# A change to a kernel

A Trainium2 kernel in Tile for eight cores. Each change is traced through the code before it is run; then its result is given, and at the end why.

## The inputs

From the reference program:

~~~python
D_MODEL = 1024
BATCH = 1
SEQ = 512
DEPTH = 1
HEAD_DIM = 64
RWKV_HEADS = 8
RWKV_WIDTH = RWKV_HEADS * HEAD_DIM
ATT_Q_HEADS = 8
ATT_KV_HEADS = 2
ATT_GROUP = ATT_Q_HEADS // ATT_KV_HEADS
ATT_WIDTH = ATT_Q_HEADS * HEAD_DIM
KV_WIDTH = ATT_KV_HEADS * HEAD_DIM
WINDOW = 128
BLOCK = 128
DECAY_LORA = 32
ICLR_LORA = 32
GATE_LORA = 96
D_FF = 2816
N_BRANCH = 2
RMS_EPS = 1e-6
GN_EPS = 64e-5
RWKV_COLS = 3 * RWKV_WIDTH + DECAY_LORA + ICLR_LORA + GATE_LORA
ATT_COLS = ATT_WIDTH + 2 * KV_WIDTH
GATE_COLS = N_BRANCH * D_MODEL
IN_COLS = RWKV_COLS + ATT_COLS + GATE_COLS
kernel_name = "rwkv7_swa_sink_macaron_hybrid"
_first_inputs = setup_float32
_narrow_inputs = setup_float32
~~~

The reference program's inputs, by name, type and shape, before any split over the cores:

~~~text
x: bfloat16 [1, 512, 1024]
ffn1_norm: bfloat16 [1, 1024]
ffn1_w_gate: bfloat16 [1, 1024, 2816]
ffn1_w_up: bfloat16 [1, 1024, 2816]
ffn1_w_down: bfloat16 [1, 2816, 1024]
mix_norm: bfloat16 [1, 1024]
w_in: bfloat16 [1, 1024, 4512]
rwkv_mu: bfloat16 [1, 1696]
rwkv_w0: bfloat16 [1, 512]
rwkv_w_lora_up: bfloat16 [1, 32, 512]
rwkv_a0: bfloat16 [1, 512]
rwkv_a_lora_up: bfloat16 [1, 32, 512]
rwkv_g_lora_up: bfloat16 [1, 96, 512]
rwkv_k_k: bfloat16 [1, 512]
rwkv_k_a: bfloat16 [1, 512]
rwkv_r_k: bfloat16 [1, 8, 64]
rwkv_ln_w: bfloat16 [1, 512]
rwkv_ln_b: bfloat16 [1, 512]
attn_q_norm: bfloat16 [1, 64]
attn_k_norm: bfloat16 [1, 64]
attn_sinks: bfloat16 [1, 8]
w_branch_rwkv: bfloat16 [1, 512, 1024]
w_branch_attn: bfloat16 [1, 512, 1024]
w_out: bfloat16 [1, 1024, 1024]
ffn2_norm: bfloat16 [1, 1024]
ffn2_w_gate: bfloat16 [1, 1024, 2816]
ffn2_w_up: bfloat16 [1, 1024, 2816]
ffn2_w_down: bfloat16 [1, 2816, 1024]
final_norm: bfloat16 [1, 1024]
~~~

## The kernel

This version passes the check below. Parts that the changes do not touch are left out, as marked.

~~~python
import contextlib
from concourse import mybir, bass
RG = [list(range(8))]
BF = mybir.dt.bfloat16
F32 = mybir.dt.float32
U16 = mybir.dt.uint16
ACT = mybir.ActivationFunctionType
OP = mybir.AluOpType
AX = mybir.AxisListType
EXP_SET = "exp_and_others"
D, T, FF, NW = 1024, 512, 352, 800
MT = [(0, 128), (128, 128), (256, 96)]
# ... lines 13 to 25 left out
def kernel(tc, ins, outs):
    nc = tc.nc
    mm = nc.tensor.matmul
    act = nc.scalar.activation
    V, G = nc.vector, nc.gpsimd
    with tc.sbuf_pool(name="sb", bufs=1) as sb, tc.sbuf_pool(name="tmp", bufs=2) as tp, tc.psum_pool(
        name="psb", bufs=6
    ) as ppb, tc.psum_pool(name="psa", bufs=2) as ppa:
        def bank(name, dt=F32, tag="b"):
            pool = ppb if tag == "b" else ppa
            return pool.tile([128, 512] if dt == F32 else [128, 1024], dt, name=name, tag=tag)
# ... lines 37 to 49 left out
        ident = const_mask("ident", [128, 128], BF, [([[-1, 128]], OP.is_equal, 0, 1)])
        ones = sb.tile([128, 128], BF, name="ones")
# ... lines 52 to 58 left out
        mhalf = sb.tile([128, 8], F32, name="mhalf")
        V.memset(mhalf[:], -0.5)
        identf = sb.tile([128, 128], F32, name="identf")
# ... lines 62 to 67 left out
        def load_ffn(f, after=None):
            ds = []
            for nm in ("gate", "up"):
                t = sb.tile([128, 8, FF], BF, name=f"{f}{nm}", tag=f"w{nm}")
                src = ins[f"{f}_w_{nm}"][0].rearrange("(k p) f -> p k f", p=128)
# ... lines 73 to 90 left out
        xo = sb.tile([64, D], BF, name="xo")
        nc.sync.dma_start(xo[:], ins["x"][0, bass.ds(pid * 64, 64), :])
        win = sb.tile([128, 8, NW], BF, name="win")
# ... lines 94 to 97 left out
        brow = sb.tile([1, 768], BF, name="brow")
# ... lines 99 to 116 left out
        nc.sync.dma_start(win[:, :, 352:416], wsrc[:, :, bass.ds(pid * 64 + 1696, 64)])
        kvh = nc.sync.snap(pid // 4)
        nc.sync.dma_start(win[:, :, 416:480], wsrc[:, :, bass.ds(kvh * 64 + 2208, 64)])
        nc.sync.dma_start(win[:, :, 480:544], wsrc[:, :, bass.ds(kvh * 64 + 2336, 64)])
        for j in range(2):
            nc.sync.dma_start(
                win[:, :, 544 + j * 128 : 672 + j * 128], wsrc[:, :, bass.ds(pid * 128 + 2464 + j * 1024, 128)]
            )
        frow = sb.tile([1, D], BF, name="frow")
        nc.sync.dma_start(frow[:], ins["final_norm"][0:1, :])
# ... lines 127 to 131 left out
        G.tensor_tensor(dsh[:], dsh[:], ident[:], OP.subtract)
        amask = sb.tile([128, 256], F32, name="amask")
        G.memset(amask[:], 0.0)
        G.affine_select(out=amask[:], in_=amask[:], pattern=[[1, 256]], compare_op=OP.is_gt, fill=-1e30, base=0, channel_multiplier=-1)
        G.affine_select(out=amask[:], in_=amask[:], pattern=[[-1, 256]], compare_op=OP.is_ge, fill=-1e30, base=128, channel_multiplier=1)
        sel = sb.tile([128, 4, 64], BF, name="sel")
        G.memset(sel[:], 0.0)
        pw_out = {}
        for n in ("LakT", "AT0", "A0", "MrbT", "MrkT"):
            pw_out[n] = sb.tile([128, 4, 128], BF, name=n)
            G.memset(pw_out[n][:], 0.0)
        def bc(ap, n=4):
            return ap.unsqueeze(1).to_broadcast([ap.shape[0], n, ap.shape[1]])
        E_ = mybir.EngineType
# ... lines 146 to 151 stand in the diff
                n_ = src.shape[-1]
                mm(wu[:, 0:n_], lhsT=ident[:], rhs=src, start=True, stop=True, skip_group_check=True)
        wu0 = bank("wu0", tag="a")
        for _ in range(8):
            mm(wu0[:], lhsT=ones[:], rhs=onew[:], start=True, stop=True, skip_group_check=True)
        cols = sb.tile([128, 32], F32, name="cols")
        rt_ps = bank("rt_ps", BF, "a")
        nc.tensor.transpose(rt_ps[:, 0:8], rows[0:8, :], ident[0:8, 0:8])
        V.tensor_copy(cols[:, 0:8], rt_ps[:, 0:8])
# ... lines 161 to 163 left out
        for i in range(4):
            junk = tp.tile([128, D], BF, name="junk", tag="j2")
            act(junk[:], xt[i][:], ACT.Square, accum_out=ss1[:, i : i + 1])
            for k in range(8):
                nc.tensor.transpose(
                    xps[k // 2][:, (k % 2) * 512 + i * 128 : (k % 2) * 512 + i * 128 + 128],
                    xt[i][:, k * 128 : k * 128 + 128],
                    ident[:],
                )
# ... lines 173 to 186 stand in the diff
            for i in range(4):
                V.tensor_scalar(dg1[:, i, :], identf[:], rs1[:, i : i + 1], None, OP.mult)
# ... lines 189 to 202 stand in the diff
                    if nm == "gate":
                        tg = sb.tile([128, T], F32, name="tg", tag=f"ft{mi}")
                        V.tensor_tensor(tg[0:mn, :], p[0:mn, :], rb[0:mn, :], OP.mult)
                        act(tg[0:mn, :], tg[0:mn, :], ACT.Silu)
                        V.scalar_tensor_tensor(tg[0:mn, :], tg[0:mn, :], 0.5, rb[0:mn, :], OP.mult, OP.mult)
# ... lines 208 to 295 stand in the diff
                hb[:].rearrange("p t k -> p k t"), pv,
                cols[:, gcol + half * 4 : gcol + half * 4 + 4].unsqueeze(2).to_broadcast([128, 4, 64]), OP.mult,
# ... lines 298 to 316 stand in the diff
            dg = sb.tile([64, 64], F32, name="dg")
            V.tensor_scalar(dg[:], identf[0:64, 0:64], rs[:], None, OP.mult)
            pr_ = bank("prb2", tag="a")
            mm(pr_[:, 0:64], lhsT=onef[0:64, :], rhs=dg[:], start=True, stop=True)
# ... lines 321 to 343 stand in the diff
            return ev1[k // 4][:, i * 128 : i * 128 + 128, k % 4]
        def hall(k):
            return ev1[k // 4][:, :, k % 4]
        def t4(name, dt=BF):
            return sb.tile([128, 4, 64], dt, name=name)
        def b4(ap):
            return ap.unsqueeze(2).to_broadcast([128, 4, 64])
        def flat(t):
            return t[:].rearrange("p a b -> p (a b)")
# ... lines 353 to 364 stand in the diff
        gths = [sb.tile([128, T], F32, name=f"gth{j}", tag=f"ft{j}") for j in range(2)]
        def gate_act(j):
            act(gths[j][:], gths[j][:], ACT.Tanh, scale=0.5)
# ... lines 368 to 385 stand in the diff
        V.memset(lt[64:65, :], 1.0)
        V.memset(shp1[:, 0:1], 0.0)
        V.tensor_tensor(shp1[:, 1 : T + 1], pl1[0:64, :], rbf[0:64, :], OP.mult)
        rt = sb.tile([128, 4], F32, name="rt")
# ... lines 390 to 405 stand in the diff
        for i in range(4):
            mm(pza[:, i * 128 : i * 128 + 128], lhsT=lt[:, i * 128 : i * 128 + 128], rhs=wza[:], start=(i == 0), stop=(i == 3))
        pgt = [bank("pgt0", tag="a"), None]
        gate_mm(pgt[0], 0, range(4))
        pds = []
        for j in range(2):
            pd_ = bank("pds")
            pds.append(pd_)
            mm(pd_[:, 0:384], lhsT=dsh[:], rhs=pm_[:, 2 * j : 2 * j + 2, :].rearrange("p a b -> p (a b)"), start=True, stop=False)
            if j == 0:
                mm(pd_[:, 192:384], lhsT=esh[:], rhs=pm_[:, 0, :], start=False, stop=True)
            else:
# ... lines 418 to 423 stand in the diff
        aa = t4("aa", F32)
        V.tensor_scalar(aa[:], th[:, :, 64:128], 1.0, 0.5, OP.add, OP.mult)
        lwf = flat(lw)
        pc1 = bank("pc1")
# ... lines 428 to 431 left out
        mm(pc2[0:64, 256:512], lhsT=ones[:, 0:64], rhs=lwf, start=True, stop=True)
# ... lines 433 to 435 left out
        for j in range(2):
            V.tensor_tensor(
                rkv[:, 2 * j : 2 * j + 2, :], rkv[:, 2 * j : 2 * j + 2, :], pds[j][:, 0:384].rearrange("p (a b) -> p a b", a=2), OP.add
            )
        r_, k_, v_ = rkv[:, :, 0:64], rkv[:, :, 64:128], rkv[:, :, 128:192]
        kkr = t4("kkr", F32)
        V.tensor_tensor(kkr[:], k_, bc(KK), OP.mult)
        E2 = sb.tile([128, 2, 4, 64], BF, name="E2")
        act(E2[:].rearrange("p c a b -> p (c a b)"), pc1[:], ACT.Exp)
        kq = t4("kq", F32)
        act(kq[:], kkr[:], ACT.Square)
        En = t4("En")
        act(flat(En), pc1[:, 256:512], ACT.Exp, scale=-1.0)
        Er = t4("Er")
        act(flat(Er), pc2[:, 0:256], ACT.Exp)
# ... lines 451 to 504 left out
        def pair_mask(p, mask, name):
            o = pw_out[name]
            V.copy_predicated(o[:], bc(mask[:].bitcast(U16)), p[:].rearrange("p (a b) -> p a b", a=4))
# ... lines 508 to 513 left out
        act(gths[1][:], pgt[1][:], ACT.Copy)
        gate_act(0)
        G.tensor_tensor(gths[1][:], gths[1][:], rbf, OP.mult)
# ... lines 517 to 522 left out
        shp2 = sb.tile([96, T + 1], F32, name="shp2")
        sho2 = sb.tile([96, T], F32, name="sho2", tag="x2")
        G.memset(shp2[:, 0:1], 0.0)
        act(shp2[:, 1 : T + 1], pl2[0:96, :], ACT.Copy)
        G.tensor_tensor(shp2[:, 1 : T + 1], shp2[:, 1 : T + 1], rbf[0:96, :], OP.mult)
        pqk = [None, None]
        def qk_mm(j, part=None):
            if not part:
                pqk[j] = bank(f"pqk{j}", tag="a")
            for ii in range(2) if part is None else (part,):
                for k in range(8):
                    mm(
# ... lines 535 to 541 stand in the diff
                i = 2 * j + ii
                act(vb[:, i, :], pqk[j][:, ii * 192 + 128 : ii * 192 + 192], ACT.Copy, scale=rt[:, i : i + 1])
        def qk_red(j):
            V.tensor_reduce(qf[:, 2 * j : 2 * j + 2, :], qsq[j][:].rearrange("p a (c b) -> p a c b", c=2), AX.X, OP.add)
        rt2 = rt[:].unsqueeze(2).to_broadcast([128, 4, 2])
        def qk_norm():
            V.tensor_tensor(qf[:], qf[:], rt2, OP.mult)
            V.tensor_tensor(qf[:], qf[:], rt2, OP.mult)
            V.tensor_scalar(qf[:], qf[:], 1.0 / 64, 1e-6, OP.mult, OP.add)
            G.tensor_tensor(qf[:].rearrange("p a c -> p (a c)"), qf[:].rearrange("p a c -> p (a c)"), mhalf[:, 0:8], OP.pow)
            G.tensor_tensor(qf[:], qf[:], rt2, OP.mult)
        def qk_scale(j):
            for ii in range(2):
                for c in range(2):
                    i = 2 * j + ii
                    V.scalar_tensor_tensor(
                        qb[:, i, c, :], pqk[j][:, ii * 192 + c * 64 : ii * 192 + c * 64 + 64], qf[:, i, c : c + 1],
                        bcv[:, 384 + c * 64 : 448 + c * 64], OP.mult, OP.mult,
                    )
        qkT = sb.tile([64, 2, T], BF, name="qkT", tag="x3")
        def qk_transpose(c):
            pqt = bank("pqt", BF, "a")
# ... lines 564 to 570 stand in the diff
            pscs[j] = psc
            for ii in range(2):
                i = 2 * j + ii
                if i == 0:
                    mm(psc[:, 128:256], lhsT=qkT[:, 0, 0:128], rhs=qkT[:, 1, 0:128], start=True, stop=True)
                else:
                    mm(
                        psc[:, ii * 256 : ii * 256 + 256], lhsT=qkT[:, 0, i * 128 : i * 128 + 128],
                        rhs=qkT[:, 1, i * 128 - 128 : i * 128 + 128], start=True, stop=True,
                    )
# ... lines 581 to 604 stand in the diff
            V.reciprocal(den[:], den[:])
            for i in range(4):
                V.tensor_scalar(pr[:, i, :], pr[:, i, :], den[:, i : i + 1], None, OP.mult)
        prT = sb.tile([128, 4, 2, 128], BF, name="prT", tag="recv1")
        yA = sb.tile([128, 8, 64], BF, name="yA")
        def attend():
            ppt = bank("ppt", BF, "a")
            for i in range(4):
                for c in range(2):
                    if i or c:
                        nc.tensor.transpose(
                            ppt[:, i * 256 + c * 128 : i * 256 + c * 128 + 128], pr[:, i, c * 128 : c * 128 + 128], ident[:]
                        )
            act(prT[:].rearrange("p a c b -> p (a c b)")[:, 128:1024], ppt[:, 128:1024], ACT.Copy)
            po = bank("po", tag="a")
            first = True
            for i in range(4):
                for c in range(2):
                    if i == 0 and c == 0:
                        continue
                    mm(
                        po[64:128, i * 128 : i * 128 + 128], lhsT=vb[:, i - 1 + c, :], rhs=prT[:, i, c, :],
                        start=first, stop=(i == 3 and c == 1),
                    )
                    first = False
            act(yA[64:128].rearrange("p a b -> p (a b)"), po[64:128, :], ACT.Copy)
# ... lines 631 to 633 left out
        a2a(0, gall[:].rearrange("p r j t -> p r (j t)"), gsrc[:].rearrange("p s j t -> p s (j t)"))
        X = sb.tile([128, 4, 128], BF, name="X")
        st = []
        for s in range(2):
            px = bank(f"px{s}")
            pxv = px[:, 0:256].rearrange("p (a b) -> p a b", a=2)
            mm(pxv[:, :, 0:64], lhsT=ident[:], rhs=TR1[:, 2 * s : 2 * s + 2, 0:64], start=True, stop=True, skip_group_check=True)
            for ii in range(2):
                i = 2 * s + ii
                mm(pxv[:, ii, 64:128], lhsT=LakT[:, i, :], rhs=vc[:, i, :], start=False, stop=True, skip_group_check=True)
            st.append([px, pxv, AT[:, 2 * s : 2 * s + 2, :], A[:, 2 * s : 2 * s + 2, :]])
        def cp(eng, o, i):
            if eng == "a":
                act(o, i, ACT.Copy)
            else:
                V.tensor_copy(o, i)
        yR = sb.tile([64, 8, 64], BF, name="yR")
        sgb = sb.tile([96, T], BF, name="sgb")
        Bh, Kh = t4("Bh"), t4("Kh")
        dP = sb.tile([64, 2, 64], F32, name="dP")
        gt, gl, rkk, qv = t4("gt", F32), t4("gl", F32), t4("rkk", F32), t4("qv", F32)
# ... lines 655 to 682 stand in the diff
                act(sho2[:], shp2[:, 0:T], ACT.Copy, scale=cols[0:96, 25:26])
                G.tensor_tensor(Kh[:], k2[:], Er[:], OP.mult)
                G.tensor_tensor(Bh[:], bbr[:], Er[:], OP.mult)
                G.tensor_tensor(Bh[:], Bh[:], b4(kin[:]), OP.mult)
            elif lev == 1:
                qk_mm(1, 1)
                V.scalar_tensor_tensor(sho2[:], shp2[:, 1 : T + 1], icol[0:96, 1:2], sho2[:], OP.mult, OP.add)
                G.tensor_tensor(rkk[:], r_, k2[:], OP.mult)
                G.tensor_tensor(rkk[:], rkk[:], bc(RK), OP.mult)
            elif lev == 2:
                qk_sq(1)
                act(sho2[:], sho2[:], ACT.Tanh, scale=0.5)
                qk_red(1)
                qk_norm()
                V.tensor_reduce(bon[:], rkk[:], AX.X, OP.add)
                G.tensor_scalar(sgb[:], sho2[:], 1.0, 0.5, OP.add, OP.mult)
            elif lev == 3:
                G.tensor_tensor(dP[:], Pc[:], bc(ident[0:64, 0:64], 2), OP.mult)
                G.tensor_tensor(qv[:], v_, b4(bon[:]), OP.mult)
                G.tensor_tensor(qv[:], qv[:], bc(bcl[:, 64:128]), OP.add)
            elif lev == 4:
# ... lines 704 to 707 left out
                act(flat(gt), pg_[:, 0:256], ACT.Copy)
                G.tensor_tensor(gl[:], gt[:], bc(bcl[:, 0:64]), OP.mult)
                G.tensor_tensor(qv[:], qv[:], gt[:], OP.mult)
            elif lev == 5:
# ... lines 712 to 732 left out
        S = sb.tile([64, 3, 64], F32, name="S")
# ... lines 734 to 749 left out
        for i in range(4):
            y = pY[:, i * 64 : i * 64 + 64]
            mm(y, lhsT=MrkT[:, i, :], rhs=vc[:, i, :], start=(i == 0), stop=True, skip_group_check=True)
            mm(y, lhsT=MrbT[:, i, :], rhs=Z(i), start=False, stop=True, skip_group_check=True)
        state(2)
        scores(0)
        for i in range(1, 4):
            mm(
                pY[:, i * 64 : i * 64 + 64], lhsT=QT[:, i, :], rhs=Sb[:, i - 1, :],
                start=False, stop=True, skip_group_check=True,
# ... lines 760 to 764 left out
        act(ysq[:], pYv, ACT.Square)
        yss = sb.tile([128, 4], F32, name="yss")
        V.tensor_reduce(yss[:], ysq[:], AX.X, OP.add)
        V.tensor_scalar(yss[:], yss[:], 1.0 / 64, 64e-5, OP.mult, OP.add)
        yrs = sb.tile([128, 4], F32, name="yrs")
        G.tensor_tensor(yrs[:], yss[:], mhalf[:, 0:4], OP.pow)
# ... lines 771 to 774 left out
        yo = t4("yo")
        V.tensor_tensor(yo[:], yg[:], qv[:], OP.add)
        row_max()
        pyt = bank("pyt", BF)
        for i in range(4):
            nc.tensor.transpose(pyt[0:64, i * 128 : i * 128 + 128], yo[:, i, :], ident[:])
# ... lines 781 to 791 stand in the diff
        wo = sb.tile([128, 8, D], BF, name="wo")
        late(nc.sync.dma_start(wo[:], ins["w_out"][0].rearrange("(k p) d -> p k d", p=128)), gate_inst)
        load_ffn("ffn2", gate_inst)
# ... lines 795 to 801 stand in the diff
            for dt in dts:
                for r in range(8):
                    mm(
                        p[:, (dt - d0) * 64 : (dt - d0) * 64 + 64], lhsT=wb[wsl, r, dt * 128 : dt * 128 + 128], rhs=yt[wsl, r, :],
                        start=(dt == d0 and r == 0), stop=True, skip_group_check=True,
                    )
        def gated(p, j, half, name, c0=None):
            c0 = half * 256 if c0 is None else c0
            m = sb.tile([128, 4, 64], BF, name=f"{name}{half}")
            V.tensor_tensor(
                m[:], p[:, c0 : c0 + 256].rearrange("p (k t) -> p k t", k=4),
                gall[:, half * 4 : half * 4 + 4, j, :], OP.mult,
            )
            return m
        def proj_out(ms, ks, dts):
            for k in ks:
                for dt in dts:
                    mm(
                        ps2[dt // 4][:, dt % 4 * 64 : dt % 4 * 64 + 64], lhsT=wo[:, k, dt * 128 : dt * 128 + 128], rhs=ms[k // 4][:, k % 4, :],
                        start=False, stop=True, skip_group_check=True,
                    )
        branch(pR, slice(0, 64), yRll, range(8))
        mR = [gated(pR, 0, h, "mR") for h in range(2)]
        proj_out(mR, range(8), range(8))
        mA = []
        for h in range(2):
            branch(pA[h], slice(64, 128), yAll, range(4 * h, 4 * h + 4), 4 * h)
            mA.append(gated(pA[h], 1, h, "mA", 0))
# ... lines 830 to 876 stand in the diff
~~~

## The check

Each version is built for the chip and then run in the instruction-level simulator with its race detector on. The run must end, and the outputs must be finite and agree with the reference within bounds. A version can fail by a data race, a semaphore race, a deadlock, NaN or inf, wrong values, a read of memory that it has not written, or a refusal by the build. The simulator fills memory that was never written with NaN and refuses most reads of bytes that still belong to an earlier tile. Tile gives a tile its slot at its first write; tiles of one tag take their slots in the order in which the code first writes them, while other ready work may be reordered; a deadlock over slots is found when the kernel is built.

## Change 1, to the kernel above

~~~diff
--- before.py
+++ after.py
@@ -146,6 +146,12 @@
         order = tc.manual_schedule(engines={E_.PE, E_.Activation, E_.DVE, E_.Pool})
         order.__enter__()
         selb = sb.tile([128, 16], F32, name="selb")
+        V.tensor_reduce(selb[:], ident[:].rearrange("p (r q) -> p q r", r=8), AX.X, OP.add)
+        for i in range(4):
+            V.tensor_copy(sel[:, i, i * 16 : i * 16 + 16], selb[:])
+        pairm = sb.tile([128, 2, 64], F32, name="pairm")
+        for h in range(2):
+            V.tensor_tensor(pairm[:, h, :], identf[:, 0:64], identf[:, 64:128], OP.add)
         def warm(src, n):
             wu = bank("wu", tag="a")
             for _ in range(n):
@@ -173,14 +179,14 @@
         rs1 = sb.tile([128, 4], F32, name="rs1")
         V.tensor_scalar(ss1[:], ss1[:], 1.0 / D, 1e-6, OP.mult, OP.add)
         G.tensor_tensor(rs1[:], ss1[:], mhalf[:, 0:4], OP.pow)
-        xn = sb.tile([128, 8, T], BF, name="xn", tag="xn")
+        xn = [sb.tile([128, 4, T], BF, name=f"xn{h}", tag=f"xe{h}") for h in range(2)]
         for k in range(8):
             src = xps[k // 2][:, (k % 2) * 512 : (k % 2) * 512 + 512]
             if k % 2 == 1:
-                act(xn[:, k, :], src, ACT.Copy, scale=cols[:, k : k + 1])
+                act(xn[k // 4][:, k % 4, :], src, ACT.Copy, scale=cols[:, k : k + 1])
             else:
-                V.tensor_scalar(xn[:, k, :], src, cols[:, k : k + 1], None, OP.mult)
-        rb1 = sb.tile([128, T], F32, name="rb1", tag="rb")
+                V.tensor_scalar(xn[k // 4][:, k % 4, :], src, cols[:, k : k + 1], None, OP.mult)
+        rb1 = sb.tile([128, T], F32, name="rb1")
         def make_rb1():
             dg1 = sb.tile([128, 4, 128], F32, name="dg1", tag="f2a")
             prb = bank("prb", tag="a")
@@ -189,14 +195,25 @@
                 mm(prb[:, i * 128 : i * 128 + 128], lhsT=onef[:], rhs=dg1[:, i, :], start=(i == 0), stop=(i == 3))
             act(rb1[:], prb[:], ACT.Copy)
         hs_last = [None]
-        def ffn(f, rhs, rb, recv, first=None, tok=False):
+        def ffn(f, rhs, rb, recv, cc, first=None, khalf=False):
             ps_, hs, sgs = {}, [], []
+            for mi in range(3):
+                ps_["gate", mi] = bank(f"pgate{mi}")
+            for ks in (range(4), range(4, 8)) if khalf else ():
+                for mi, (m0, mn) in enumerate(MT):
+                    for k in ks:
+                        mm(
+                            ps_["gate", mi][0:mn, :], lhsT=w[f + "gate"][:, k, m0 : m0 + mn], rhs=rhs(k),
+                            start=(k == 0), stop=(k == 7),
+                        )
             for nm in ("gate", "up"):
                 for mi, (m0, mn) in enumerate(MT):
-                    p = bank(f"p{nm}{mi}")
-                    ps_[nm, mi] = p
-                    for k in range(8):
-                        mm(p[0:mn, :], lhsT=w[f + nm][:, k, m0 : m0 + mn], rhs=rhs(k), start=(k == 0), stop=(k == 7))
+                    if nm == "up":
+                        ps_[nm, mi] = bank(f"p{nm}{mi}")
+                    p = ps_[nm, mi]
+                    if nm == "up" or not khalf:
+                        for k in range(8):
+                            mm(p[0:mn, :], lhsT=w[f + nm][:, k, m0 : m0 + mn], rhs=rhs(k), start=(k == 0), stop=(k == 7))
                     if first is not None:
                         first()
                         first = None
@@ -208,88 +225,62 @@
                         sgs.append(tg)
                     else:
                         h = sb.tile([128, T], BF, name=f"ffh{mi}")
-                        if tok:
-                            V.tensor_tensor(
-                                h[0:mn, :].rearrange("p (i s q) -> p s i q", i=4, s=8),
-                                sgs[mi][0:mn, :].rearrange("p (s i q) -> p s i q", i=4, s=8),
-                                p[0:mn, :].rearrange("p (s i q) -> p s i q", i=4, s=8), OP.mult,
-                            )
-                        else:
-                            V.tensor_tensor(h[0:mn, :], sgs[mi][0:mn, :], p[0:mn, :], OP.mult)
+                        V.tensor_tensor(
+                            h[0:mn, :].rearrange("p (i s q) -> p s i q", i=4, s=8),
+                            sgs[mi][0:mn, :].rearrange("p (s i q) -> p s i q", i=4, s=8),
+                            p[0:mn, :].rearrange("p (s i q) -> p s i q", i=4, s=8), OP.mult,
+                        )
                         hs.append(h)
                         hs_last[0] = hs[0]
-            with tc.collective(replica_groups=RG, shared_outs=[recv[0][:], recv[1][:]], sems=2) as cc:
-                for half in range(2):
-                    part = sb.tile([128, 8, 4, 64], BF, name=f"part{half}")
-                    for q in range(4):
-                        dt = half * 4 + q
-                        pd = bank("pd", tag="ab"[dt % 2])
+            for q in range(4):
+                part = sb.tile([128, 4, 256], BF, name=f"part{q}")
+                for a in range(2):
+                    pd = bank("pd", tag="ab"[a])
+                    for ii in range(2):
+                        i = 2 * a + ii
                         for mi, (m0, mn) in enumerate(MT):
-                            if tok:
-                                lhsT = hs[mi][0:mn, q * 128 : q * 128 + 128]
-                                rhs_ = w[f + "down"][0:mn, mi, half * 512 : half * 512 + 512]
-                            else:
-                                lhsT = w[f + "down"][0:mn, mi, dt * 128 : dt * 128 + 128]
-                                rhs_ = hs[mi][0:mn, :]
-                            mm(pd[:], lhsT=lhsT, rhs=rhs_, start=(mi == 0), stop=(mi == 2))
-                        if tok:
-                            dst, srcv = part[:].rearrange("p s q t -> p (s q t)")[:, q * 512 : q * 512 + 512], pd[:]
-                        else:
-                            dst, srcv = part[:, :, q, :], pd[:].rearrange("p (s t) -> p s t", s=8)
-                        if q % 2 == 0:
-                            act(dst, srcv, ACT.Copy)
-                        else:
-                            V.tensor_copy(dst, srcv)
-                    if tok:
-                        inc = cc.remote_dma_broadcast_einops(
-                            recv[half][:].rearrange("p i d -> p (i d)"), part[:].rearrange("p s q t -> p (s q t)"),
-                            remote_sem=cc.sems[half], rearrange="R (S q) F -> S (R q) F",
-                        )
+                            mm(
+                                pd[:, ii * 256 : ii * 256 + 256], lhsT=hs[mi][0:mn, i * 128 : i * 128 + 128],
+                                rhs=w[f + "down"][0:mn, mi, q * 256 : q * 256 + 256], start=(mi == 0), stop=(mi == 2),
+                            )
+                    dst = part[:, 2 * a : 2 * a + 2, :].rearrange("p i d -> p (i d)")
+                    if a == 0:
+                        V.tensor_copy(dst, pd[:])
                     else:
-                        inc = cc.remote_dma_broadcast_einops(
-                            recv[half][:].rearrange("p r q t -> p r (q t)"), part[:].rearrange("p s q t -> p s (q t)"),
-                            remote_sem=cc.sems[half], rearrange="R P S F -> S P R F",
-                        )
-                    cc.wait_inc(cc.sems[half], inc, acquire=[recv[half][:]])
-        recv = [sb.tile([128, 8, 4, 64], BF, name=f"recv{h}", tag=f"recv{h}") for h in range(2)]
-        ffn("ffn1", lambda k: xn[:, k, :], rb1, recv, make_rb1)
+                        act(dst, pd[:], ACT.Copy)
+                inc = cc.remote_dma_broadcast_einops(
+                    recv[q][:].rearrange("p i d -> p (i d)"), part[:].rearrange("p i d -> p (i d)"),
+                    remote_sem=cc.sems[q], rearrange="R (S q) F -> S (R q) F",
+                )
+                cc.wait_inc(cc.sems[q], inc, acquire=[recv[q][:]])
+        def new_recv(n):
+            return [sb.tile([128, 4, 256], BF, name=f"recv{n}{q}", tag=f"recv{q}") for q in range(4)]
+        def new_every(n):
+            return (
+                [sb.tile([128, T, 4], BF, name=f"ev{n}{h}", tag=f"ev{h}" if n == 1 else f"xe{h}") for h in range(2)],
+                sb.tile([128, 8, 64], F32, name=f"rb{n}"),
+            )
+        recv = new_recv(1)
+        ev1, rbm = new_every(1)
+        c1s = contextlib.ExitStack()
+        c1 = c1s.enter_context(
+            tc.collective(replica_groups=RG, shared_outs=[t[:] for t in (*recv, *ev1, rbm)], sems=7)
+        )
+        ffn("ffn1", lambda k: xn[k // 4][:, k % 4, :], rb1, recv, c1, make_rb1)
         rt_ps2 = bank("rt_ps2", BF, "a")
         nc.tensor.transpose(rt_ps2[:, 0:32], rows[:], ident[0:32, 0:32])
         V.tensor_copy(cols[:, 8:32], rt_ps2[:, 8:32])
         icol = sb.tile([128, 2], F32, name="icol")
         V.tensor_scalar(icol[:], cols[:, 24:26], -1.0, 1.0, OP.mult, OP.add)
         nc.scalar.preload_act_table_set(EXP_SET)
-        V.tensor_reduce(selb[:], ident[:].rearrange("p (r q) -> p q r", r=8), AX.X, OP.add)
-        for i in range(4):
-            V.tensor_copy(sel[:, i, i * 16 : i * 16 + 16], selb[:])
-        pb1 = bank("pb1", tag="b")
-        mm(pb1[:], lhsT=ones[0:1, :], rhs=brow[:, 0:512], start=True, stop=True)
-        bcv = sb.tile([128, 512], BF, name="bcv")
-        act(bcv[:], pb1[:], ACT.Copy)
-        pb2 = bank("pb2", tag="b")
-        mm(pb2[:, 0:129], lhsT=ones[0:1, :], rhs=brow[:, 512:641], start=True, stop=True)
-        bcl = sb.tile([128, 129], F32, name="bcl")
-        act(bcl[:], pb2[:, 0:129], ACT.Copy)
-        MU, KK, KA, RK, QN, KN = (bcv[:, a:b] for a, b in ((0, 192), (192, 256), (256, 320), (320, 384), (384, 448), (448, 512)))
-        fnb = sb.tile([64, D], BF, name="fnb")
-        for hh in range(2):
-            pb3 = bank("pb3", tag="b")
-            mm(pb3[0:64, :], lhsT=ones[0:1, 0:64], rhs=frow[:, hh * 512 : hh * 512 + 512], start=True, stop=True)
-            act(fnb[:, hh * 512 : hh * 512 + 512], pb3[0:64, :], ACT.Copy)
         ps1 = [bank(f"ps1{h}") for h in range(2)]
         for k in range(8):
             mm(
                 ps1[k // 4][:, k % 4 * 64 : k % 4 * 64 + 64], lhsT=xo[:, k * 128 : k * 128 + 128], rhs=ident[0:64, 0:64],
                 start=(k % 4 == 0), stop=True, skip_group_check=True,
             )
-        warm(hs_last[0][:], 6)
-        def new_every(n):
-            return (
-                [sb.tile([128, T, 4], BF, name=f"ev{n}{h}", tag=f"ev{h}") for h in range(2)],
-                sb.tile([128, 8, 64], F32, name=f"rb{n}", tag="rb"),
-            )
         hb_last = [None]
-        def send_half(cc, ps, half, gcol, ev, sq):
+        def send_half(cc, s0, ps, half, gcol, ev, sq):
             pv = ps[half][:, 0:256].rearrange("p (k t) -> p k t", k=4)
             hb = sb.tile([128, 64, 4], BF, name=f"hb{half}")
             V.tensor_tensor(
@@ -298,19 +289,17 @@
             )
             inc = cc.remote_dma_broadcast_einops(
                 ev[half][:].rearrange("p (r t) k -> p r (t k)", r=8), hb[:].rearrange("p t k -> p (t k)"),
-                remote_sem=cc.sems[half], repeat="R p f -> S p R f",
-            )
-            cc.wait_inc(cc.sems[half], inc, acquire=[ev[half][:]])
+                remote_sem=cc.sems[s0 + half], repeat="R p f -> S p R f",
+            )
+            cc.wait_inc(cc.sems[s0 + half], inc, acquire=[ev[half][:]])
             hb_last[0] = hb
             act(sq[:, half * 4 : half * 4 + 4, :], pv, ACT.Square)
-        def send_rstd(cc, sq, rb, nwarm=0, extra=None):
+        def send_rstd(cc, s0, sq, rb, nwarm=0):
             pm = bank("pm", tag="a")
             for k in range(8):
                 mm(pm[0:64, 0:1], lhsT=sq[:, k, :], rhs=dcol[:], start=(k == 0), stop=(k == 7))
             if nwarm:
                 warm(hb_last[0][:].rearrange("p t k -> p (t k)"), nwarm)
-            if extra is not None:
-                extra()
             rs = sb.tile([64, 1], F32, name="rs")
             V.tensor_scalar(rs[:], pm[0:64, 0:1], 1e-6, None, OP.add)
             G.tensor_tensor(rs[:], rs[:], mhalf[0:64, 0:1], OP.pow)
@@ -321,23 +310,43 @@
             rl = sb.tile([128, 64], F32, name="rl")
             V.tensor_copy(rl[:], pr_[:, 0:64])
             inc = cc.remote_dma_broadcast_einops(
-                rb[:], rl[:], remote_sem=cc.sems[2], repeat="R p f -> S p R f"
-            )
-            cc.wait_inc(cc.sems[2], inc, acquire=[rb[:]])
-        ev1, rbm = new_every(1)
+                rb[:], rl[:], remote_sem=cc.sems[s0 + 2], repeat="R p f -> S p R f"
+            )
+            cc.wait_inc(cc.sems[s0 + 2], inc, acquire=[rb[:]])
         x1f = sb.tile([128, 512], F32, name="x1f")
         sq1 = sb.tile([128, 8, 64], BF, name="sq", tag="sq")
-        with tc.collective(replica_groups=RG, shared_outs=[ev1[0][:], ev1[1][:], rbm[:]], sems=3) as cc:
-            for half in range(2):
-                for r in range(8):
-                    mm(
-                        ps1[half][:, 0:256], lhsT=ident[:],
-                        rhs=recv[half][:, r, :, :].rearrange("p q t -> p (q t)"),
-                        start=False, stop=True, skip_group_check=True,
-                    )
-                send_half(cc, ps1, half, 8, ev1, sq1)
-            send_rstd(cc, sq1, rbm, 7)
-        warm(hb_last[0][:].rearrange("p t k -> p (t k)"), 10)
+        def sum_shard(q):
+            for e in range(2):
+                o = ps1[q // 2][:, (2 * q + e) % 4 * 64 : (2 * q + e) % 4 * 64 + 64]
+                for i in range(4):
+                    mm(o, lhsT=recv[q][:, i, e * 128 : e * 128 + 128], rhs=sel[:, i, :], start=False, stop=True, skip_group_check=True)
+        sum_shard(0)
+        sum_shard(1)
+        send_half(c1, 4, ps1, 0, 8, ev1, sq1)
+        pb1 = bank("pb1", tag="b")
+        mm(pb1[:], lhsT=ones[0:1, :], rhs=brow[:, 0:512], start=True, stop=True)
+        bcv = sb.tile([128, 512], BF, name="bcv")
+        act(bcv[:], pb1[:], ACT.Copy)
+        pb2 = bank("pb2", tag="b")
+        mm(pb2[:, 0:129], lhsT=ones[0:1, :], rhs=brow[:, 512:641], start=True, stop=True)
+        bcl = sb.tile([128, 129], F32, name="bcl")
+        act(bcl[:], pb2[:, 0:129], ACT.Copy)
+        MU, KK, KA, RK, QN, KN = (bcv[:, a:b] for a, b in ((0, 192), (192, 256), (256, 320), (320, 384), (384, 448), (448, 512)))
+        fnb = sb.tile([128, 512], BF, name="fnb")
+        pb3 = bank("pb3", tag="b")
+        for hh in range(2):
+            mm(
+                pb3[hh * 64 : hh * 64 + 64, :], lhsT=ones[0:1, 0:64], rhs=frow[:, hh * 512 : hh * 512 + 512],
+                start=True, stop=True,
+            )
+        act(fnb[:], pb3[:], ACT.Copy)
+        warm(bcv[:], 3)
+        sum_shard(2)
+        sum_shard(3)
+        send_half(c1, 4, ps1, 1, 8, ev1, sq1)
+        send_rstd(c1, 4, sq1, rbm, 7)
+        c1s.close()
+        warm(hb_last[0][:].rearrange("p t k -> p (t k)"), 8)
         for h in range(2):
             act(x1f[:, h * 256 : h * 256 + 256], ps1[h][:, 0:256], ACT.Copy)
         def htok(k, i):
@@ -353,12 +362,13 @@
         def gate_mm(p, j, ks):
             for k in ks:
                 mm(p[:], lhsT=win[:, k, 544 + j * 128 : 672 + j * 128], rhs=hall(k), start=(k == 0), stop=(k == 7))
-        gsrc = sb.tile([128, 8, 2, 64], BF, name="gsrc")
+        gsrc = sb.tile([128, 8, 2, 64], BF, name="gsrc", tag="frow")
         gall = sb.tile([128, 8, 2, 64], BF, name="gall")
         yAll = sb.tile([128, 8, 64], BF, name="yAll")
         yRll = sb.tile([64, 8, 64], BF, name="yRll")
+        ev2, rb2 = new_every(2)
         ycc = contextlib.ExitStack()
-        cy = ycc.enter_context(tc.collective(replica_groups=RG, shared_outs=[gall[:], yAll[64:128], yRll[:]], sems=3))
+        cy = ycc.enter_context(tc.collective(replica_groups=RG, shared_outs=[gall[:], yAll[64:128], yRll[:], ev2[0][:], ev2[1][:], rb2[:]], sems=6))
         def a2a(n, dst, src):
             inc = cy.remote_dma_broadcast_einops(dst, src, remote_sem=cy.sems[n], rearrange="R P S F -> S P R F")
             cy.wait_inc(cy.sems[n], inc, acquire=[dst])
@@ -368,18 +378,25 @@
             G.tensor_scalar(gsrc[:, :, j, :], gths[j][:].rearrange("p (s t) -> p s t", s=8), 1.0, 0.5, OP.add, OP.mult)
         rbf = rbm[:].rearrange("p r t -> p (r t)")
         pl1 = bank("pl1")
-        for k in range(8):
-            mm(pl1[0:64, :], lhsT=win[:, k, 192:256], rhs=hall(k), start=(k == 0), stop=(k == 7))
+        prk = [bank(f"prk{j}") for j in range(2)]
+        def pl1_mm(ks):
+            for k in ks:
+                mm(pl1[0:64, :], lhsT=win[:, k, 192:256], rhs=hall(k), start=(k == 0), stop=(k == 7))
+        def prk_mm(j, ks):
+            for ii in range(2):
+                for k in ks:
+                    mm(
+                        prk[j][:, ii * 192 : ii * 192 + 192], lhsT=htok(k, 2 * j + ii), rhs=win[:, k, 0:192],
+                        start=(k == 0 and ii == 0), stop=True, skip_group_check=True,
+                    )
+        pl1_mm(range(4))
+        prk_mm(0, range(4))
+        pl1_mm(range(4, 8))
+        prk_mm(0, range(4, 8))
         prt = bank("prt", tag="a")
         for i in range(4):
             mm(prt[:, i : i + 1], lhsT=rbf[0:1, i * 128 : i * 128 + 128], rhs=onef[0:1, 0:1], start=(i == 0), stop=(i == 3))
-        prk = [bank(f"prk{j}") for j in range(2)]
-        for i in range(4):
-            for k in range(8):
-                mm(
-                    prk[i // 2][:, (i % 2) * 192 : (i % 2) * 192 + 192], lhsT=htok(k, i), rhs=win[:, k, 0:192],
-                    start=(k == 0), stop=(k == 7),
-                )
+        prk_mm(1, range(8))
         shp1 = sb.tile([64, T + 1], F32, name="shp1")
         sho1 = sb.tile([64, T], F32, name="sho1", tag="x0")
         lt = sb.tile([65, T], BF, name="lt")
@@ -390,16 +407,14 @@
         gate_inst = V.tensor_copy(rt[:], prt[:, 0:4])
         act(sho1[:], shp1[:, 0:T], ACT.Copy, scale=cols[0:64, 24:25])
         V.scalar_tensor_tensor(sho1[:], shp1[:, 1 : T + 1], icol[0:64, 0:1], sho1[:], OP.mult, OP.add)
-        pm_ = sb.tile([128, 4, 192], BF, name="pmu")
-        rkv = sb.tile([128, 4, 192], F32, name="rkv", tag="recv0")
+        pm_ = sb.tile([128, 4, 192], BF, name="pmu", tag="brow")
+        rkv = sb.tile([128, 4, 192], F32, name="rkv")
         def prk_src(i):
             return prk[i // 2][:, (i % 2) * 192 : (i % 2) * 192 + 192]
         for i in (0, 1):
             act(rkv[:, i, :], prk_src(i), ACT.Copy, scale=rt[:, i : i + 1])
         act(lt[0:32, :], sho1[0:32, :], ACT.Tanh)
         V.tensor_copy(lt[32:64, :], sho1[32:64, :])
-        for i in (2, 3):
-            act(rkv[:, i, :], prk_src(i), ACT.Copy, scale=rt[:, i : i + 1])
         for i in range(4):
             V.scalar_tensor_tensor(pm_[:, i, :], prk_src(i), rt[:, i : i + 1], MU, OP.mult, OP.mult)
         pza = bank("pza")
@@ -418,6 +433,8 @@
                 mm(pd_[:, 0:384], lhsT=esh[:], rhs=pm_[:, 1:3, :].rearrange("p a b -> p (a b)"), start=False, stop=True)
         th = sb.tile([128, 4, 128], F32, name="th", tag="f2a")
         act(flat(th), pza[:], ACT.Tanh, scale=0.5)
+        for i in (2, 3):
+            act(rkv[:, i, :], prk_src(i), ACT.Copy, scale=rt[:, i : i + 1])
         lw = sb.tile([128, 4, 64], BF, name="lw")
         CW = -0.5 * 0.6065306597126334
         V.tensor_scalar(lw[:], th[:, :, 0:64], 1.0, CW, OP.add, OP.mult)
@@ -535,7 +552,7 @@
                         pqk[j][:, ii * 192 : ii * 192 + 192], lhsT=htok(k, 2 * j + ii), rhs=win[:, k, 352:544],
                         start=(k == 0), stop=(k == 7),
                     )
-        qsq = [sb.tile([128, 2, 128], F32, name=f"qsq{j}") for j in range(2)]
+        qsq = [sb.tile([128, 2, 128], F32, name=f"qsq{j}", tag=f"part{2 + j}") for j in range(2)]
         def qk_sq(j):
             act(qsq[j][:], pqk[j][:, 0:384].rearrange("p (a b) -> p a b", a=2)[:, :, 0:128], ACT.Square)
             for ii in range(2):
@@ -564,7 +581,7 @@
             for i in range(4):
                 nc.tensor.transpose(pqt[0:64, i * 128 : i * 128 + 128], qb[:, i, c, :], ident[:])
             act(qkT[:, c, :], pqt[0:64, 0:512], ACT.Copy)
-        sc = sb.tile([128, 4, 256], F32, name="sc", tag="part0")
+        sc = [sb.tile([128, 2, 256], F32, name=f"sc{j}", tag=f"part{j}") for j in range(2)]
         pscs = [None, None]
         def scores(j):
             psc = bank("psc", tag="a")
@@ -581,24 +598,25 @@
         def masked(j):
             psc = pscs[j]
             if j == 0:
-                G.memset(sc[:, 0, 0:128], -1e30)
-                V.tensor_tensor(sc[:, 0, 128:256], psc[:, 128:256], amask[:, 128:256], OP.add)
-                V.tensor_tensor(sc[:, 1, :], psc[:, 256:512], amask[:], OP.add)
+                G.memset(sc[0][:, 0, 0:128], -1e30)
+                V.tensor_tensor(sc[0][:, 0, 128:256], psc[:, 128:256], amask[:, 128:256], OP.add)
+                V.tensor_tensor(sc[0][:, 1, :], psc[:, 256:512], amask[:], OP.add)
             else:
-                V.tensor_tensor(sc[:, 2:4, :], psc[:].rearrange("p (a b) -> p a b", a=2), bc(amask[:], 2), OP.add)
+                V.tensor_tensor(sc[1][:], psc[:].rearrange("p (a b) -> p a b", a=2), bc(amask[:], 2), OP.add)
         mx = sb.tile([128, 4], F32, name="mx")
         snk8 = sb.tile([128, 1], F32, name="snk8")
         nmx = sb.tile([128, 4], F32, name="nmx")
-        pr = sb.tile([128, 4, 256], BF, name="pr")
+        pr = sb.tile([128, 4, 256], BF, name="pr", tag="xo")
         den = sb.tile([128, 4], F32, name="den")
         esk = sb.tile([128, 4], F32, name="esk")
         def row_max():
-            V.tensor_reduce(mx[:], sc[:], AX.X, OP.max)
+            for j in range(2):
+                V.tensor_reduce(mx[:, 2 * j : 2 * j + 2], sc[j][:], AX.X, OP.max)
             V.tensor_scalar(snk8[:], bcl[:, 128:129], 8.0, None, OP.mult)
             V.tensor_scalar(nmx[:], mx[:], snk8[:], -0.125, OP.max, OP.mult)
         def exps(js):
             for i in js:
-                act(pr[:, i, :], sc[:, i, :], ACT.Exp, bias=nmx[:, i : i + 1], scale=0.125, accum_out=den[:, i : i + 1])
+                act(pr[:, i, :], sc[i // 2][:, i % 2, :], ACT.Exp, bias=nmx[:, i : i + 1], scale=0.125, accum_out=den[:, i : i + 1])
         def probs():
             act(esk[:], nmx[:], ACT.Exp, bias=bcl[:, 128:129])
             V.tensor_tensor(den[:], den[:], esk[:], OP.add)
@@ -655,28 +673,34 @@
         bon = sb.tile([128, 4], F32, name="bon")
         pws = {}
         for lev in range(7):
+            cur, xbs, nx = [(t_[1], t_[2], t_[3]) for t_ in st], [], []
             for s in range(2):
-                px, pxv, ATs, As = st[s]
-                xb = tp.tile([128, 2, 128], BF, name="xb", tag=f"xb{s}")
-                nat = na = nxt = None
+                _, ATs, As = cur[s]
+                nat = na = None
                 if lev < 6:
                     nat = bank("nat")
                     for ii in range(2):
                         mm(nat[:, ii * 128 : ii * 128 + 128], lhsT=As[:, ii, :], rhs=ATs[:, ii, :], start=True, stop=True)
-                    if lev < 5:
-                        na = bank("na")
-                        for ii in range(2):
-                            mm(na[:, ii * 128 : ii * 128 + 128], lhsT=ATs[:, ii, :], rhs=As[:, ii, :], start=True, stop=True)
+                if lev < 5:
+                    na = bank("na")
+                    for ii in range(2):
+                        mm(na[:, ii * 128 : ii * 128 + 128], lhsT=ATs[:, ii, :], rhs=As[:, ii, :], start=True, stop=True)
+                nx.append((nat, na))
+            for s in range(2):
+                xb = tp.tile([128, 2, 128], BF, name="xb", tag=f"xb{s}")
+                xbs.append(xb)
+                cp("av"[s], flat(xb), st[s][0][:, 0:256])
+                if lev < 6:
                     nxt = tp.tile([128, 4, 128], BF, name="nxt", tag=f"nxt{s}")
                     st[s][2], st[s][3] = nxt[:, 0:2, :], nxt[:, 2:4, :]
-                cp("a" if s == 0 else "v", flat(xb), px[:, 0:256])
-                if nat is not None:
                     nf = flat(nxt)
-                    cp("v" if s == 0 else "a", nf[:, 0:256], nat[:, 0:256])
-                    if na is not None:
-                        cp("a" if s == 0 else "v", nf[:, 256:512], na[:, 0:256])
+                    cp("va"[s], nf[:, 0:256], nx[s][0][:, 0:256])
+                    if lev < 5:
+                        cp("av"[s], nf[:, 256:512], nx[s][1][:, 0:256])
+            for s in range(2):
+                pxv, ATs, _ = cur[s]
                 for ii in range(2):
-                    mm(pxv[:, ii, :], lhsT=ATs[:, ii, :], rhs=xb[:, ii, :], start=False, stop=True, skip_group_check=True)
+                    mm(pxv[:, ii, :], lhsT=ATs[:, ii, :], rhs=xbs[s][:, ii, :], start=False, stop=True, skip_group_check=True)
             if lev == 0:
                 qk_mm(1, 0)
                 qk_red(0)
@@ -781,11 +805,10 @@
         act(yR[:].rearrange("p a b -> p (a b)"), pyt[0:64, 0:512], ACT.Copy)
         a2a(2, yRll[:], yR[:])
         exps(range(4))
-        warm(yo[:].rearrange("p a b -> p (a b)"), 14)
+        warm(yo[:].rearrange("p a b -> p (a b)"), 10)
         probs()
         attend()
         a2a(1, yAll[64:128], yA[64:128])
-        ycc.close()
         wb = sb.tile([128, 8, D], BF, name="wb")
         late(nc.sync.dma_start(wb[64:128, :, :], ins["w_branch_attn"][0].rearrange("(r p) d -> p r d", p=64)), gate_inst)
         late(nc.sync.dma_start(wb[0:64, :, :], ins["w_branch_rwkv"][0].rearrange("(r p) d -> p r d", p=64)), gate_inst)
@@ -795,7 +818,6 @@
         pA = [bank(f"pA{h}", tag="a") for h in range(2)]
         pR = bank("pR")
         ps2 = [bank(f"ps2{h}") for h in range(2)]
-        ev2, rb2 = new_every(2)
         for h in range(2):
             mm(ps2[h][:, 0:256], lhsT=identf[:], rhs=x1f[:, h * 256 : h * 256 + 256], start=True, stop=True, skip_group_check=True)
         def branch(p, wsl, yt, dts, d0=0):
@@ -830,47 +852,49 @@
         proj_out(mA, range(4), range(8))
         x2f = sb.tile([128, 512], F32, name="x2f", tag="x1f")
         sq2 = sb.tile([128, 8, 64], BF, name="sq2", tag="sq")
-        with tc.collective(replica_groups=RG, shared_outs=[ev2[0][:], ev2[1][:], rb2[:]], sems=3) as cc:
-            for half in range(2):
-                proj_out(mA, range(4, 8), range(4 * half, 4 * half + 4))
-                send_half(cc, ps2, half, 16, ev2, sq2)
+        for half in range(2):
+            proj_out(mA, range(4, 8), range(4 * half, 4 * half + 4))
+            send_half(cy, 3, ps2, half, 16, ev2, sq2)
+        for h in range(2):
+            act(x2f[:, h * 256 : h * 256 + 256], ps2[h][:, 0:256], ACT.Copy)
+        send_rstd(cy, 3, sq2, rb2, 4)
+        ycc.close()
+        recv2 = new_recv(2)
+        oall = [sb.tile([128, 8, 256], BF, name=f"oall{h}", tag=f"ev{h}") for h in range(2)]
+        c2s = contextlib.ExitStack()
+        c2 = c2s.enter_context(tc.collective(replica_groups=RG, shared_outs=[t[:] for t in (*recv2, *oall)], sems=6))
+        ffn("ffn2", lambda k: ev2[k // 4][:, :, k % 4], rb2[:].rearrange("p r t -> p (r t)"), recv2, c2, khalf=True)
+        x3 = bank("x3")
+        for dt in range(8):
+            hp = dt // 4 * 64
+            mm(
+                x3[hp : hp + 64, dt % 4 * 128 : dt % 4 * 128 + 128], lhsT=x2f[:, dt * 64 : dt * 64 + 64], rhs=identf[:],
+                start=(dt % 4 == 0), stop=True, skip_group_check=True,
+            )
+        for q in range(4):
+            hp = q // 2 * 64
+            for i in range(4):
+                mm(
+                    x3[hp : hp + 64, q % 2 * 256 : q % 2 * 256 + 256], lhsT=sel[:, i, :], rhs=recv2[q][:, i, :],
+                    start=False, stop=True, skip_group_check=True,
+                )
+        fss = sb.tile([128, 1], F32, name="fss")
+        fj = tp.tile([128, 512], F32, name="fj", tag="j2")
+        act(fj[:], x3[:], ACT.Square, accum_out=fss[:])
+        pf = bank("pf", tag="a")
+        mm(pf[:, 0:1], lhsT=pairm[:].rearrange("p a b -> p (a b)"), rhs=fss[:], start=True, stop=True)
+        fr = sb.tile([128, 1], F32, name="fr")
+        V.tensor_scalar(fr[:], pf[:, 0:1], 1.0 / D, 1e-6, OP.mult, OP.add)
+        G.tensor_tensor(fr[:], fr[:], mhalf[:, 0:1], OP.pow)
+        ob = sb.tile([128, 512], BF, name="ob")
+        odst = outs[0][0].rearrange("(r p) (h c x) -> h c p r x", p=64, h=2, c=2)
+        for c in range(2):
+            cs = slice(c * 256, c * 256 + 256)
+            V.scalar_tensor_tensor(ob[:, cs], x3[:, cs], fr[:], fnb[:, cs], OP.mult, OP.mult)
+            inc = c2.remote_dma_broadcast_einops(oall[c][:], ob[:, cs], remote_sem=c2.sems[4 + c], repeat="R p f -> S p R f")
+            c2.wait_inc(c2.sems[4 + c], inc, acquire=[oall[c][:]])
+        c2s.close()
+        for c in range(2):
             for h in range(2):
-                act(x2f[:, h * 256 : h * 256 + 256], ps2[h][:, 0:256], ACT.Copy)
-            send_rstd(cc, sq2, rb2)
-        x3 = [bank(f"x3{h}") for h in range(2)]
-        for dt in range(8):
-            mm(
-                x3[dt // 4][0:64, dt % 4 * 128 : dt % 4 * 128 + 128], lhsT=x2f[:, dt * 64 : dt * 64 + 64], rhs=identf[:],
-                start=(dt % 4 == 0), stop=True, skip_group_check=True,
-            )
-        recv2 = [sb.tile([128, 4, 512], BF, name=f"recv2{h}", tag=f"recv{h}") for h in range(2)]
-        ffn("ffn2", lambda k: ev2[k // 4][:, :, k % 4], rb2[:].rearrange("p r t -> p (r t)"), recv2, tok=True)
-        oall = [sb.tile([64, 8, 512], BF, name=f"oall{h}", tag="wb" if h == 0 else "xn") for h in range(2)]
-        odst = outs[0][0].rearrange("(r p) d -> p r d", p=64)
-        with tc.collective(replica_groups=RG, shared_outs=[oall[0][:], oall[1][:]], sems=2) as cc:
-            for half in range(2):
-                for i in range(4):
-                    mm(x3[half][0:64, :], lhsT=sel[:, i, :], rhs=recv2[half][:, i, :], start=False, stop=True, skip_group_check=True)
-            fss = sb.tile([64, 2], F32, name="fss")
-            for half in range(2):
-                fj = tp.tile([64, 512], F32, name="fj", tag="j2")
-                act(fj[:], x3[half][0:64, :], ACT.Square, accum_out=fss[:, half : half + 1])
-            fs = sb.tile([64, 1], F32, name="fs")
-            V.tensor_tensor(fs[:], fss[:, 0:1], fss[:, 1:2], OP.add)
-            V.tensor_scalar(fs[:], fs[:], 1.0 / D, 1e-6, OP.mult, OP.add)
-            fr = sb.tile([64, 1], F32, name="fr")
-            G.tensor_tensor(fr[:], fs[:], mhalf[0:64, 0:1], OP.pow)
-            ob = sb.tile([64, D], BF, name="ob")
-            for half in range(2):
-                V.scalar_tensor_tensor(
-                    ob[:, half * 512 : half * 512 + 512], x3[half][0:64, :], fr[:], fnb[:, half * 512 : half * 512 + 512],
-                    OP.mult, OP.mult,
-                )
-            for h in range(2):
-                inc = cc.remote_dma_broadcast_einops(
-                    oall[h][:], ob[:, h * 512 : h * 512 + 512], remote_sem=cc.sems[h], repeat="R p f -> S p R f"
-                )
-                cc.wait_inc(cc.sems[h], inc, acquire=[oall[h][:]])
-        for h in range(2):
-            nc.sync.dma_start(odst[:, :, h * 512 : h * 512 + 512], oall[h][:])
+                (nc.sync if h else nc.scalar).dma_start(odst[h, c], oall[c][h * 64 : h * 64 + 64])
         order.__exit__(None, None, None)
~~~

### Trace

1. Hunks in order.
   - `selb`, `sel` move up; new `pairm` [128,2,64] F32 (DVE).
   - `xn` becomes two tiles, tags `xe0`, `xe1`; `rb1` loses `tag="rb"`.
   - `ffn`: gate banks created first, optional k halves, token order always, four `part{q}`/`recv{q}` quarters, semaphores 0 to 3 of a passed-in collective.
   - `new_every`: `ev1` in `ev{h}`, `ev2` in `xe{h}`, `rb{n}` without a tag. `c1` opens before ffn1 with 7 sems.
   - `send_half`, `send_rstd` take offset `s0`; `sum_shard` through `sel`; `bcv`, `bcl`, `fnb` move, `fnb` is now [128,512].
   - `gsrc`, `pm_`, `pr`, `qsq`, `sc` get borrowed tags; `rkv` gets its own. `cy` has 6 sems and holds `ev2`, `rb2`.
   - `prk`/`pl1` k-halves; `rkv` copies 2, 3 later; level loop regrouped; tail rebuilt around one `x3` bank and `c2`.

2. `sel`. `selb[p,q]` sums `ident[p, r*16+q]` over r, so it is 1 where p%16==q, with q below 16. Copies go to columns i*16 of `sel[:, i, :]`, after the Pool memset printed earlier. `pairm[p,h,c] = identf[p,c]+identf[p,64+c]` is 1 where p%64==c. Both inputs start at partition 0, so no quadrant mismatch. The lines that fill `identf` are left out; `make_rb1` reads it later, and nothing printed shows an unfilled read.

3. Does the token order fit `sum_shard`? `h` column i*128+s*16+q holds token s*64+i*16+q. For q=0, a=0, ii=1: lhsT is columns 128 to 255, output partitions are (s,q), `pd[:, 256:512]`. "R (S q) F -> S (R q) F" puts 16 partitions per sender at R*16. `sum_shard(3)`, e=1: output block 2*3+1=7, `ps1[1]` columns 192 to 255, d from 896; the sum over (R,q) with `sel[:, i, :]` lands on token i*16+q. Agreement.

4. Accumulation bits. In `pd`, ii=0 finishes its three matmuls before ii=1's `start` clears the bank's bits; data remains. In `prk_mm(0, range(4))`, only k=0, ii=0 starts; ii=1's first matmul finds clear bits and overwrites; the second half accumulates. The Trainium skill's PSUM page states this: a write without the first flag overwrites where the bit is clear and adds where it is set. `khalf` groups are in three separate banks. `pb3` and `x3` start once per 64-partition half, which are different quadrants. Closed.

5. Semaphores. `c1`: ffn uses 0..3, `send_half` 4+0 and 4+1, `send_rstd` 4+2, total 7. `cy`: 0..2 for `a2a`, 3, 4, 5. `c2`: 0..3 and 4+c. Each index is used once per collective, so no two of its broadcasts share a semaphore.

6. Borrowed tags. First, what is the default tag? In `ffn`, `h = sb.tile([128, T], BF, name=f"ffh{mi}")` makes three tiles alive together in a pool with `bufs=1`; all three are read by every down matmul group. Had the tag been the variable name `h`, the passing version could not have built. Likewise the old `tag="part0"` of `sc` names a tile whose variable is `part`. So an untagged tile with a name takes the name as its tag.
   - `gsrc` after `frow` (2048 bytes each): `frow` is last read by `pb3`, earlier. `pm_` after `brow`: 1536 bytes each. `pr` after `xo`: 2048 each. `sc0`, `sc1`, `qsq` fit 2048-byte `part` slots and end before ffn2.
   - `ev2` after `xn`, `oall` after `ev1`, `recv21` after `prT`: each earlier tile's last read stands before the collective that owns the later one opens.

7. The tag `"rb"` is gone in two places. `rb1 = sb.tile([128, T], F32, name="rb1")` and, in `new_every`, `sb.tile([128, 8, 64], F32, name=f"rb{n}")`. With n=1 the second name is also `"rb1"`. Do the two tiles share a slot? By step 6 both have tag `rb1`; both are 2048 bytes per partition; `sb` has `bufs=1`. So one slot serves both.

8. Which is written first? Code order: `ev1, rbm = new_every(1)`, then `tc.collective(replica_groups=RG, shared_outs=[t[:] for t in (*recv, *ev1, rbm)], sems=7)` is entered, then `ffn("ffn1", ...)`. Only inside it does `first()` call `make_rb1`, with `act(rb1[:], prb[:], ACT.Copy)`. A peer may write a shared output once the collective has announced it ready, so its entry must already own the address of `rbm`. Entry therefore takes the `rb1` slot for `rbm` before `rb1` has been written.

9. Follow the wait. `act(rb1[:], ...)` needs the slot, hence the release of `rbm`. `rbm` is released after its last reader, and the readers include `V.tensor_tensor(shp1[:, 1 : T + 1], pl1[0:64, :], rbf[0:64, :], OP.mult)`. That reads data sent by `send_rstd(c1, 4, sq1, rbm, 7)`, which needs `sq1`, hence `ps1`, `recv`, `part`, `hs`, and `V.tensor_tensor(tg[0:mn, :], p[0:mn, :], rb[0:mn, :], OP.mult)`, where `rb` is `rb1`. A cycle: `rb1` waits on `rbm`, which waits on `rb1`. Tiles of one tag take their slots in the order in which the code first writes them, and the entry stands before `make_rb1`, so no reordering escapes.

10. Could entry not count as taking the slot? Then `rbm`'s first write would be the send in `send_rstd`, after the last gate read of `rb1`, and the slot would simply pass on. The printed lines do not show the entry's internals, so this stays as residual doubt. In the earlier version, `rb1` and `rbm` shared tag `"rb"` safely because the collective holding `rbm` was entered after ffn1; here the order is reversed.

11. Remaining places. Level loop: `px0`, `px1`, two `nat`, two `na` make 6 "b" banks for 6 slots; the copies free four before the next level. At level 0, `cur` is taken before `st` is overwritten, and `xbs[s]` pairs with the old `ATs`. Tail: `ob` partition h*64+p, column c*256+x, matches `odst[h, c]` as p, r, x. `pf` adds the two halves of `fss` by p%64. Both `fr` operands are in SBUF, as Pool requires.

12. Weighing. Data layout, bits and semaphore indices agree. The one fault is the doubled name `rb1` in a one-slot pool, with `rbm` held from the entry of `c1` until after reads that depend on `rb1`. The cycle does not vary with timing, and slot deadlocks are found when the kernel is built. The forecast is a deadlock.

Verdict before the run: it deadlocks (chance of passing: 12 in 100).

### Result

The version deadlocked.

~~~text
concourse.bass_interp.DeadlockException: Deadlock detected!
Tile rb1_301 (needed by I-333, InstActivation from kernel.py::196) is waiting for a slot of tag 'rb1' (without tag= or offset=, a tile's tag is its name) of pool 'sb' (bufs=1); all of that tag's slots are held by rb1_308.
If the tiles on a line above must be live at the same time, raise bufs= for their tag or give some of them another tag.
Core 0, ins I-335, InstTensorTensor from kernel.py::222 deadlocked waiting for instruction I-333, InstActivation from kernel.py::196 to complete in instruction I-335
Core 0, ins I-336, InstActivation from kernel.py::223 deadlocked waiting for instruction I-335, InstTensorTensor from kernel.py::222 to complete in instruction I-336
Core 0, ins I-336, InstActivation from kernel.py::223 deadlocked waiting for instruction I-333, InstActivation from kernel.py::196 to start in instruction I-336
Core 0, ins I-337, InstTensorScalarPtr from kernel.py::224 deadlocked waiting for instruction I-333, InstActivation from kernel.py::196 to complete in instruction I-337
Core 0, ins I-337, InstTensorScalarPtr from kernel.py::224 deadlocked waiting for instruction I-336, InstActivation from kernel.py::223 to complete in instruction I-337
Core 0, ins I-337, InstTensorScalarPtr from kernel.py::224 deadlocked waiting for instruction I-335, InstTensorTensor from kernel.py::222 to start in instruction I-337
Core 0, ins I-347, InstTensorTensor from kernel.py::222 deadlocked waiting for instruction I-333, InstActivation from kernel.py::196 to complete in instruction I-347
Core 0, ins I-347, InstTensorTensor from kernel.py::222 deadlocked waiting for instruction I-337, InstTensorScalarPtr from kernel.py::224 to start in instruction I-347
Core 0, ins I-348, InstActivation from kernel.py::223 deadlocked waiting for instruction I-347, InstTensorTensor from kernel.py::222 to complete in instruction I-348
Core 0, ins I-348, InstActivation from kernel.py::2
~~~

## Trying a fix

Steps 7 to 9 found it: `rb1_301`, needed by I-333 at line 196, waits for tag `rb1`'s single slot, held by `rb1_308`, the tile `rbm`. A different slot is needed; `rb2`'s suits, since `cy` opens after ffn1's last read of `rb1`. The message is cut.

~~~diff
--- before.py
+++ after.py
@@ -187,5 +187,5 @@
             else:
                 V.tensor_scalar(xn[k // 4][:, k % 4, :], src, cols[:, k : k + 1], None, OP.mult)
-        rb1 = sb.tile([128, T], F32, name="rb1")
+        rb1 = sb.tile([128, T], F32, name="rb1", tag="rb2")
         def make_rb1():
             dg1 = sb.tile([128, 4, 128], F32, name="dg1", tag="f2a")
~~~

`rbm` alone now uses tag `rb1`. In slot `rb2`, `rb1` is written and read within ffn1; only later does `cy` claim it for `rb2`, so that wait ends. Both tiles take 2048 bytes per partition, so no space is added. The other borrowed tags follow their last reads. A second fault in the PSUM order, the merged collectives or left-out lines could still show, but the printed code favours a pass. Chance of passing: 77 in 100.

The patched version passed the check.

The run passed, which confirms that the wait between `rb1` and `rbm` was the fault and that no second one lay behind it in the check; the patched version was not run on a chip. The patch cures the fault and keeps the change. It gives up a separate slot for `rb2`: the entry of `cy` now also waits for ffn1's last read of `rb1`. A name of its own for `rbm` would be another place to mend.

## Why change 1 failed

An untagged tile takes its name as its tag, as the message states, and a shared output holds its slot from the entry of its collective. A tile that this output's own data depends on therefore cannot be first written in that slot after the entry. Before the change the two tiles shared tag `rb` safely, because the collective holding `rbm` was entered after ffn1 had finished with `rb1`.

On a chip. The build stops while the instructions are being ordered, so no program exists and nothing reaches a chip.

The trace in hindsight. Steps 7 to 9 decided it. Step 10's doubt whether entry takes the slot is settled by the message, in which the slot is already held while the `rb1` write waits. Step 6 inferred from `ffh{mi}` that an untagged tile's tag is its name; the message states that rule.

Step 2 rested on left-out lines for the filling of `identf`. The checks of steps 3 to 5 and 11 concern lines that the patched version keeps, and it passes.

To carry over. When a change removes `tag=` from tiles in a `bufs=1` pool, expand every f-string name and look for two tiles that now share one. When a change enters a collective earlier, with or without a change of tags, check that no shared output's slot is still to be first written by a tile that this output's data depends on.
